# A change to a kernel

A Trainium2 kernel in Tile for eight cores. Each change is traced through the code before it is run; then its result is given, and at the end why.

## The inputs

From the reference program:

~~~python
D_MODEL = 1024
BATCH = 1
SEQ = 512
DEPTH = 1
CHUNK = 64
MIX_WIDTH = D_MODEL
CONV_W = MIX_WIDTH // 2
LRU_W = MIX_WIDTH - CONV_W
N_CONV_HEADS = 8
N_LRU_HEADS = 8
CONV_HD = CONV_W // N_CONV_HEADS
LRU_HD = LRU_W // N_LRU_HEADS
SHORT_CONV_K = 3
LRU_CONV_K = 4
LRU_C = 8.0
N_IN = 3 * CONV_W + 2 * LRU_W
PEER_HEADS = 8
PEER_TOPK = 16
N_KEYS = 128
N_EXPERTS = N_KEYS * N_KEYS
PEER_DK = 128
PEER_DK_HALF = PEER_DK // 2
PEER_BLOCK = 128
EPS = 1e-6
kernel_name = "hybrid_conv_rglru_peer_adaln_block"
_drawn_inputs = setup_float32
def setup_float32(seed: int = 0) -> dict:
    key = jax.random.key(0)
    ks = jax.random.split(key, 24)
    f32 = jnp.float32
    L = DEPTH
    def nrm(k, shape, scale):
        return jax.random.normal(k, shape, f32) * scale
    a8 = jax.random.uniform(ks[13], (L, N_LRU_HEADS, LRU_HD), f32, 0.9, 0.999)
    a_base = a8 ** (1.0 / LRU_C)
    lru_lambda = jnp.log(a_base) - jnp.log1p(-a_base)
    return {
        "x": nrm(ks[0], (BATCH, SEQ, D_MODEL), 1.0),
        "c": nrm(ks[1], (BATCH, D_MODEL), 1.0),
        "w_ada": nrm(ks[2], (L, D_MODEL, 6 * D_MODEL), 0.5 * D_MODEL ** -0.5),
        "b_ada": nrm(ks[3], (L, 6 * D_MODEL), 0.02),
        "norm1_g": 1.0 + nrm(ks[4], (L, D_MODEL), 0.02),
        "w_in": nrm(ks[5], (L, D_MODEL, N_IN), D_MODEL ** -0.5),
        "conv_a_w": nrm(ks[6], (L, SHORT_CONV_K, CONV_W), SHORT_CONV_K ** -0.5),
        "conv_b_w": nrm(ks[7], (L, LRU_CONV_K, LRU_W), LRU_CONV_K ** -0.5),
        "conv_b_b": nrm(ks[8], (L, LRU_W), 0.02),
        "w_r": nrm(ks[9], (L, N_LRU_HEADS, LRU_HD, LRU_HD), LRU_HD ** -0.5),
        "b_r": nrm(ks[10], (L, N_LRU_HEADS, LRU_HD), 0.02),
        "w_i": nrm(ks[11], (L, N_LRU_HEADS, LRU_HD, LRU_HD), LRU_HD ** -0.5),
        "b_i": nrm(ks[12], (L, N_LRU_HEADS, LRU_HD), 0.02),
        "lru_lambda": lru_lambda,
        "gn_a": 1.0 + nrm(ks[14], (L, CONV_W), 0.02),
        "gn_b": 1.0 + nrm(ks[15], (L, LRU_W), 0.02),
        "w_out": nrm(ks[16], (L, MIX_WIDTH, D_MODEL), MIX_WIDTH ** -0.5),
        "norm2_g": 1.0 + nrm(ks[17], (L, D_MODEL), 0.02),
        "w_q": nrm(ks[18], (L, D_MODEL, PEER_HEADS * PEER_DK), D_MODEL ** -0.5),
        "sub_keys": nrm(ks[19], (L, PEER_HEADS, 2, N_KEYS, PEER_DK_HALF), PEER_DK_HALF ** -0.5),
        "expert_u": nrm(ks[20], (L, N_EXPERTS, D_MODEL), D_MODEL ** -0.5),
        "expert_v": nrm(ks[21], (L, N_EXPERTS, D_MODEL), PEER_HEADS ** -0.5),
        "final_g": 1.0 + nrm(ks[22], (D_MODEL,), 0.02),
    }
def setup_float32(seed=0):
    import zlib
    import numpy as np
    out = dict(_drawn_inputs(seed))
    spreads = {}
    factors = {'norm1_g': 5.495,
     'conv_b_b': 3.281,
     'b_r': 53.912,
     'b_i': 48.931,
     'gn_a': 22.112,
     'gn_b': 53.321,
     'norm2_g': 29.417,
     'final_g': 22.299}
    for name, (base, spread) in spreads.items():
        noise = np.random.default_rng([zlib.crc32(name.encode()), seed]).standard_normal(out[name].shape)
        drawn = base * np.exp(spread * noise) if base else spread * noise
        out[name] = __import__('jax').numpy.asarray(drawn.astype(out[name].dtype))
    for name, factor in factors.items():
        out[name] = (out[name] * factor).astype(out[name].dtype)
    return out
def setup_inputs():
    return {k: jnp.asarray(v).astype(jnp.bfloat16) for k, v in setup_float32(0).items()}
~~~

## The kernel

This version passes the check below. Parts that the changes do not touch are left out, as marked.

~~~python
from concourse import mybir
import concourse.bass as bass
from concourse.masks import make_identity
ALL = ("core_a", "core_b", "hbm")
GROUPS = [list(range(8))]
BF = mybir.dt.bfloat16
HF = mybir.dt.float16
F32 = mybir.dt.float32
I32 = mybir.dt.int32
ACT = mybir.ActivationFunctionType
OP = mybir.AluOpType
AX = mybir.AxisListType
EPS = 1e-6
NEG = -3.0e38
def input_shard_spec():
    return {
        "w_ada": (None, None, ALL),
        "b_ada": (None, ALL),
        "conv_a_w": (None, None, ALL),
        "conv_b_w": (None, None, ALL),
        "conv_b_b": (None, ALL),
        "w_r": (None, ALL, None, None),
# ... lines 23 to 29 left out
def kernel(tc, ins, outs):
    nc = tc.nc
    V, S, T, G = nc.vector, nc.scalar, nc.tensor, nc.gpsimd
    def coll(dst, src, stream=None, **kw):
        with tc.collective(replica_groups=GROUPS, shared_outs=[dst], sems=1, stream=stream) as cc:
            (r,) = cc.sems
            inc = cc.remote_dma_broadcast_einops(dst, src, remote_sem=r, **kw)
            cc.wait_inc(r, inc, acquire=[dst])
    pid = nc.sync.partition_id()
    with tc.sbuf_pool(name="const", bufs=1) as cp, \
# ... lines 40 to 42 left out
        def pa(shape, dt):
            return pp.tile(shape, dt, tag="a", bufs=2, name="psa")
        def pb(shape, dt):
            return pp.tile(shape, dt, tag="b", bufs=2, name="psb")
        def pc(shape, dt):
            return pp.tile(shape, dt, tag="c", bufs=4, name="psc")
        def pu2(shape, dt):
            return pp.tile(shape, dt, tag="u", bufs=2, name="psu")
        idf = cp.tile([128, 128], F32, name="idf")
        make_identity(nc, idf[:])
        with tc.sbuf_pool(name="front", bufs=1) as fp:
            crow = fp.tile([9, 128], BF, name="crow")
            V.memset(crow[:], 0.0)
            nc.scalar.dma_start(out=crow[8:9, 64:128], in_=ins["lru_lambda"][0, :, :])
            nc.scalar.dma_start(out=crow[0:8, :], in_=ins["c"][0, :].rearrange("(k p) -> k p", p=128))
            rowsA = fp.tile([32, 128], BF, name="rowsA")
            V.memset(rowsA[:], 0.0)
            rowsB = fp.tile([16, 128], BF, name="rowsB")
            wri = fp.tile([128, 2, 64], BF, name="wri")
            cbr = fp.tile([128, 64], BF, name="cbr")
            fgrow = cp.tile([8, 128], BF, name="fgrow")
            sq, gq = nc.scalar, nc.gpsimd
            sq.dma_start(out=rowsA[0:6, :], in_=ins["b_ada"][0, :].rearrange("(k p) -> k p", p=128))
            sq.dma_start(out=rowsA[6:14, :], in_=ins["norm1_g"][0, :].rearrange("(k p) -> k p", p=128))
            gq.dma_start(out=rowsA[15:16, 64:128], in_=ins["b_r"][0, :, :])
            gq.dma_start(out=rowsA[16:17, 64:128], in_=ins["b_i"][0, :, :])
            gq.dma_start(out=rowsA[18:21, 0:64], in_=ins["conv_a_w"][0, :, :])
            gq.dma_start(out=rowsA[17:21, 64:128], in_=ins["conv_b_w"][0, :, :])
            gq.dma_start(out=rowsA[21:22, 64:128], in_=ins["conv_b_b"][:, :])
            gq.dma_start(out=wri[64:128, 0, :], in_=ins["w_r"][0, 0, :, :])
            gq.dma_start(out=wri[64:128, 1, :], in_=ins["w_i"][0, 0, :, :])
            gq.dma_start(out=cbr[64:65, :], in_=ins["conv_b_b"][:, :])
            gq.dma_start(out=rowsB[0:8, :], in_=ins["norm2_g"][0, :].rearrange("(k p) -> k p", p=128))
            gq.dma_start(out=rowsB[8:16, 0:64], in_=ins["gn_a"][0, :].rearrange("(k p) -> k p", p=64))
            gq.dma_start(out=rowsB[8:16, 64:128], in_=ins["gn_b"][0, :].rearrange("(k p) -> k p", p=64))
            gq.dma_start(out=fgrow[:], in_=ins["final_g"][:].rearrange("(k p) -> k p", p=128))
            queue = []
            def depend(late, early):
                tc.add_manual_dep(late.ins, early.ins.name,
                                  mybir.DependencyInfo(mybir.DependencyClass.Sync, mybir.DependencyReason.DATA), reason="throttle")
            def bulk(out, in_, window=5):
                d = nc.sync.dma_start(out=out, in_=in_)
                if len(queue) >= window:
                    tc.add_manual_dep(d.ins, queue[-window].ins.name,
                                      mybir.DependencyInfo(mybir.DependencyClass.Sync, mybir.DependencyReason.DATA), reason="throttle")
                queue.append(d)
                return d
            xt = fp.tile([128, 4, 1024], BF, name="xt")
            def loadx(lo):
                for tt in (lo, lo + 1):
                    bulk(xt[:, tt, :], ins["x"][0, tt * 128:(tt + 1) * 128, :])
            wada = wp.tile([128, 8, 768], BF, tag="w16", bufs=2, name="wada")
            for k in range(8):
                bulk(wada[:, k, :], ins["w_ada"][0, k * 128:(k + 1) * 128, :])
            win = fp.tile([128, 8, 5, 64], BF, name="win")
            secs = (1, 3, 2, 4, 0)
            def loadw(slot):
                bulk(win[:, :, slot, :], ins["w_in"][0, :, bass.ds(pid * 64 + secs[slot] * 512, 64)].rearrange("(k p) c -> p k c", p=128))
            loadx(0)
            for slot in (1, 0, 3, 2):
                loadw(slot)
            loadx(2)
            def uvtile(nm):
                return wp.tile([128, 1024], BF, tag="uv", bufs=16, name=nm)
            us = []
            xown = fp.tile([128, 2, 256], BF, name="xown")
            def loadu(n, win_=5):
                for i in range(len(us), n):
                    u = uvtile("u")
                    bulk(u[:], ins["expert_u"][0, i * 128:(i + 1) * 128, :], win_)
                    us.append(u)
            loadw(4)
            loadu(8)
            wout = wp.tile([128, 8, 1024], BF, tag="w16", bufs=2, name="wout")
            for hf in range(2):
                for q in range(4):
                    bulk(wout[hf * 64:(hf + 1) * 64, q * 2:(q + 1) * 2, :],
                         ins["w_out"][0, hf * 512 + q * 128:hf * 512 + (q + 1) * 128, :].rearrange("(r c) f -> c r f", c=64))
            keys = fp.tile([128, 4, 2, 2, 64], BF, name="keys")
            wq = wp.tile([128, 8, 1024], BF, tag="w16", bufs=2, name="wq")
            def loadug(lo, hi, gate):
                for i in range(lo, hi):
                    u = uvtile("u")
                    depend(bulk(u[:], ins["expert_u"][0, i * 128:(i + 1) * 128, :], 3), gate)
                    us.append(u)
            def loadwq(lo, hi, gate):
                for k in range(lo, hi):
                    d = bulk(wq[:, k, :], ins["w_q"][0, k * 128:(k + 1) * 128, :], 3)
                    depend(d, gate)
            if True:
                for hh in range(2):
                    for c in range(2):
                        d = bulk(keys[:, :, c, hh, :], ins["sub_keys"][0, hh * 4:(hh + 1) * 4, c, :, :].rearrange("h n d -> n h d"), 3)
            idh = cp.tile([128, 128], HF, name="idh")
            idb = cp.tile([128, 128], BF, name="idb")
            epst = cp.tile([128, 1], F32, name="epst")
            V.memset(epst[:], EPS)
            dum = cp.tile([128, 1], F32, name="dum")
            def preload(fn):
                S.activation(dum[:], epst[:], fn)
            preload(ACT.Tanh)
            ones = cp.tile([128, 256], BF, name="ones")
            V.memset(ones[:], 1.0)
            cin = fp.tile([128, 515], HF, name="cin")
            L = slice(64, 128)
            C = slice(0, 64)
            V.memset(cin[L, 0:3], 0.0)
            cina = fp.tile([128, 514], F32, name="cina")
            V.memset(cina[C, 0:2], 0.0)
            V.tensor_copy(idb[:], idf[:])
            V.tensor_copy(idh[:], idf[:])
            def warm(n):
                pw = pc([128, 256], F32)
                for _ in range(n):
                    T.matmul(pw[:], ones[:, 0:128], ones[:], start=True, stop=True)
            cT = pa([128, 10], BF)
            T.transpose(cT[:, 0:9], crow[:], idb[0:9, 0:9])
            ch = fp.tile([128, 8], F32, name="ch")
            V.tensor_scalar(ch[:], cT[:, 0:8], 0.5, None, OP.mult)
            cth = fp.tile([128, 8], F32, name="cth")
            S.activation(cth[:], cT[:, 0:8], ACT.Tanh, scale=0.5)
            lam = fp.tile([128, 1], F32, name="lam")[L, :]
            V.tensor_copy(lam, cT[L, 8:9])
            sm = fp.tile([128, 10], F32, name="sm")
            V.tensor_scalar(sm[L, 0:1], lam, -1.0, None, OP.mult)
            V.tensor_tensor(sm[L, 1:2], sm[L, 0:1], lam, OP.max)
            cact = fp.tile([128, 8], HF, name="cact")
# ... lines 170 to 174 left out
            mhalf = cp.tile([128, 1], F32, name="mhalf")
            V.memset(mhalf[:], -0.5)
            rT = pa([128, 32], BF)
            T.transpose(rT[:], rowsA[:], idb[0:32, 0:32])
            par = cp.tile([128, 32], F32, name="par")
# ... lines 180 to 186 left out
            sp, sn = sm[L, 8:9], sm[L, 9:10]
            V.tensor_copy(par[:], rT[:])
            cbh = fp.tile([128, 1], BF, name="cbh")
            V.tensor_copy(cbh[L, :], par[L, 21:22])
            hbp = pa([128, 2], F32)
            for w in range(2):
                T.matmul(hbp[L, w:w + 1], wri[L, w, :], cbh[L, :], start=True, stop=True)
            hb = fp.tile([128, 2], F32, name="hb")
            V.tensor_tensor(hb[L, :], hbp[L, :], par[L, 15:17], OP.add)
            V.tensor_scalar(hb[L, :], hb[L, :], 0.5, None, OP.mult)
            wg = fp.tile([128, 4, 2, 64], HF, name="wg")
            dg = fp.tile([128, 4, 64], HF, name="dg")
            da = fp.tile([128, 3, 64], F32, name="da")
            for t in range(4):
                V.tensor_scalar(wg[L, t, :, :], wri[L, :, :], par[L, 17 + t:18 + t], None, OP.mult)
                G.tensor_scalar(dg[L, t, :], idf[L, 64:128], par[L, 17 + t:18 + t], None, OP.mult)
                if t:
                    G.tensor_scalar(da[C, t - 1, :], idf[C, 0:64], par[C, 17 + t:18 + t], None, OP.mult)
            ss = fp.tile([128, 4], F32, name="ss")
            xn = fp.tile([128, 4, 1024], HF, name="xn")
            rs = fp.tile([128, 4], F32, name="rs")
            xnT = fp.tile([128, 8, 512], HF, name="xnT")
            def xsq(tt, eng):
                junk = fp.tile([128, 1024], BF, tag="junk", bufs=2, name="junk")
                if eng is S:
                    S.activation(junk[:], xt[:, tt, :], ACT.Square, accum_out=ss[:, tt:tt + 1])
                else:
                    V.scalar_tensor_tensor(junk[:], xt[:, tt, :], 1.0, xt[:, tt, :], OP.mult, OP.mult, accum_out=ss[:, tt:tt + 1])
            def xscale(tt, r):
                V.tensor_scalar(xn[:, tt, :], xt[:, tt, :], r, None, OP.mult)
            def xtr(tt):
                pt = pc([128, 8, 128], HF)
                for dt in range(8):
                    T.transpose(pt[:, dt, :], xn[:, tt, dt * 128:(dt + 1) * 128], idh[:])
                return pt
            def xev(tt, pt, eng):
                if eng is S:
                    S.activation(xnT[:, :, tt * 128:(tt + 1) * 128], pt[:], ACT.Copy)
                else:
                    V.tensor_copy(xnT[:, :, tt * 128:(tt + 1) * 128], pt[:])
            xsq(0, S)
            ps = pa([128, 6], F32)
            for j in range(6):
                for k in range(8):
                    T.matmul(ps[:, j:j + 1], wada[:, k, j * 128:(j + 1) * 128], cact[:, k:k + 1], start=(k == 0), stop=(k == 7))
            adaown = fp.tile([128, 6], F32, name="adaown")
            V.tensor_tensor(adaown[:], ps[:], par[:, 0:6], OP.add)
            ada = cp.tile([128, 8, 6], F32, name="ada")
            coll(ada[:], adaown[:], repeat="R p f -> S p R f")
            warm(8)
            xsq(1, V)
            S.activation(rs[:, 0:2], ss[:, 0:2], ACT.Sqrt, scale=1.0 / 1024, bias=epst[:])
            preload(ACT.Tanh)
            V.reciprocal(rs[:, 0:2], rs[:, 0:2])
            xscale(0, rs[:, 0:1])
            xscale(1, rs[:, 1:2])
            pt0 = xtr(0)
            pt1 = xtr(1)
            xev(0, pt0, V)
            xev(1, pt1, S)
            adaf = ada[:].rearrange("p r f -> p (r f)")
            sh1, sc1, g1c, sh2, sc2, g2c = (adaf[:, 8 * s:8 * s + 8] for s in range(6))
            UT = wp.tile([128, 8, 2048], BF, name="UT")
            ucount = [0]
            pend = []
            def ut(tag=None):
                i = ucount[0]
                ucount[0] += 1
                pt = (pc if tag == "c" else pu2)([128, 8, 128], BF)
                for dt in range(8):
                    T.transpose(pt[:, dt, :], us[i][:, dt * 128:(dt + 1) * 128], idb[:])
                pend.append((i, pt))
            def uc(eng):
                i, pt = pend.pop(0)
                if eng is S:
                    S.activation(UT[:, :, i * 128:(i + 1) * 128], pt[:], ACT.Copy)
                else:
                    V.tensor_copy(UT[:, :, i * 128:(i + 1) * 128], pt[:])
            def rsqrt(nm, src, scale, n):
                w = fp.tile([128, 2, n], F32, tag="rw" + nm, bufs=1, name="rw" + nm)
                V.tensor_scalar(w[:, 0, :], src, scale, EPS, OP.mult, OP.add)
                G.tensor_tensor(w[:, 1, :], w[:, 0, :], mhalf[:].to_broadcast([128, n]), OP.pow)
                return w[:, 1, :]
            A1 = cp.tile([128, 8], F32, name="A1")
            V.scalar_tensor_tensor(A1[:], sc1, 1.0, par[:, 6:14], OP.add, OP.mult)
            sh1h = cp.tile([128, 8], HF, name="sh1h")
            wins = fp.tile([128, 8, 5, 64], HF, name="wins")
            V.tensor_copy(sh1h[:], sh1)
            for lo in (0, 2):
                for k in range(8):
                    if k % 8 in (1, 4, 7):
                        S.activation(wins[:, k, lo:lo + 2, :], win[:, k, lo:lo + 2, :], ACT.Copy, scale=A1[:, k:k + 1])
                    else:
                        V.tensor_scalar(wins[:, k, lo:lo + 2, :], win[:, k, lo:lo + 2, :], A1[:, k:k + 1], None, OP.mult)
            for k in range(8):
                gw = G.tensor_scalar(wins[:, k, 4, :], win[:, k, 4, :], A1[:, k:k + 1], None, OP.mult)
            xsq(2, S)
            xsq(3, V)
            rsw = rsqrt("x", ss[:, 2:4], 1.0 / 1024, 2)
            gpid = nc.gpsimd.partition_id()
            for hh in range(2):
                for qd in range(4):
                    for t2 in range(2):
                        depend(G.dma_start(out=xown[qd * 32 + t2 * 16:qd * 32 + t2 * 16 + 16, hh, :],
                                    in_=ins["x"][0, bass.ds(gpid * 16 + (hh * 2 + t2) * 128, 16), qd * 256:(qd + 1) * 256]), gw)
            zb = fp.tile([128, 4], F32, name="zb")
            zbp = pa([128, 4], F32)
            for k in range(8):
# ... lines 295 to 301 left out
            HS = (slice(0, 256), slice(256, 512))
            def ft(nm, dt=F32, shape=(128, 512)):
                return fp.tile(list(shape), dt, name=nm)
# ... lines 305 to 311 left out
            g1b = ft("g1b", F32, (128, 256))
            def zmm(h, lo):
                z = pc([128, 256], F32)
                for k in range(8):
                    T.matmul(z[:], wins[:, k, lo:lo + 2, :].rearrange("p a b -> p (a b)"), xnT[:, k, HS[h]], start=(k == 0), stop=(k == 7))
                return z
            def gates_mm(h):
                ri = pc([128, 2, 256], F32)
                for w in range(2):
                    for t in range(4):
                        T.matmul(ri[L, w, :], wg[L, t, w, :], cin[L, 256 * h + t:256 * h + t + 256], start=(t == 0), stop=(t == 3))
                xp = pa([128, 256], F32)
                for t in range(4):
                    T.matmul(xp[L, :], dg[L, t, :], cin[L, 256 * h + t:256 * h + t + 256], start=(t == 0), stop=False)
                T.matmul(xp[L, :], cbr[64:65, :], ones[64:65, :], start=False, stop=True)
                return ri, xp
            def ga_tr(h, ri):
                S.activation(tr[L, HS[h]], ri[L, 0, :], ACT.Tanh, scale=0.5, bias=hb[L, 0:1])
                S.activation(ti[L, HS[h]], ri[L, 1, :], ACT.Tanh, scale=0.5, bias=hb[L, 1:2])
            def ga_av(h):
                S.activation(av[L, HS[h]], tr[L, HS[h]], ACT.Exp, scale=sn, bias=sn)
                S.activation(th[L, HS[h]], tr[L, HS[h]], ACT.Tanh, scale=sp, bias=sp)
            def ga_gt(h):
                S.activation(gt[L, HS[h]], gp[L, HS[h]], ACT.Tanh, scale=0.7978845608028654 * 0.044715)
            def gate_dve(h, xp):
                V.scalar_tensor_tensor(iu[L, HS[h]], ti[L, HS[h]], 1.0, xp[L, :], OP.add, OP.mult)
                V.tensor_tensor(m2[L, HS[h]], av[L, HS[h]], av[L, HS[h]], OP.mult)
                V.scalar_tensor_tensor(m2[L, HS[h]], m2[L, HS[h]], 1.0, th[L, HS[h]], OP.add, OP.mult)
            def ev_cin(h, z1):
                V.tensor_scalar(cin[L, 3 + 256 * h:259 + 256 * h], z1[L, :], zb[L, 0:1], None, OP.add)
            def ev_gc(h, z1):
                S.activation(gc[C, HS[h]], z1[C, :], ACT.Identity, bias=zb[C, 0:1])
            def ev_gr(h, z2):
                V.tensor_scalar(gr[L, HS[h]], z2[L, :], zb[L, 1:2], None, OP.add)
            def ev_sq(h, z2):
                S.activation(gp[L, HS[h]], z2[L, :], ACT.Square, bias=zb[L, 1:2])
            def ev_gp(h):
                V.scalar_tensor_tensor(gp[L, HS[h]], gp[L, HS[h]], 1.0 / 0.044715, gr[L, HS[h]], OP.add, OP.mult)
            def ev_cina(h, z2):
                V.scalar_tensor_tensor(cina[C, 2 + 256 * h:258 + 256 * h], z2[C, :], zb[C, 1:2], gc[C, HS[h]], OP.add, OP.mult)
            def zcmm(h):
                zc = pc([64, 2, 256], F32)
                for k in range(8):
                    T.matmul(zc[:, 0, :], wins[:, k, 4, :], xnT[:, k, HS[h]], start=(k == 0), stop=(k == 7))
                for t in range(3):
                    T.matmul(zc[:, 1, :], da[C, t, :], cina[C, 256 * h + t:256 * h + t + 256], start=(t == 0), stop=(t == 2))
                return zc
            def ev_gt(h):
                V.scalar_tensor_tensor(gt[L, HS[h]], gt[L, HS[h]], 1.0, gr[L, HS[h]], OP.add, OP.mult)
            def msqrt(h):
                S.activation(m2[L, HS[h]], m2[L, HS[h]], ACT.Sqrt, scale=0.25)
            def ev_z3(h, zc):
                S.activation(z3s[C, HS[h]], zc[:, 0, :], ACT.Identity, bias=zb[C, 2:3])
            def lru_end(h, zc):
                V.tensor_tensor(iu[L, HS[h]], iu[L, HS[h]], m2[L, HS[h]], OP.mult)
                V.tensor_tensor_scan(hs[L, HS[h]], av[L, HS[h]], iu[L, HS[h]], 0.0 if h == 0 else hs[L, 255:256], OP.mult, OP.add)
                V.tensor_tensor(Y[C, HS[h]], zc[:, 1, :], z3s[C, HS[h]], OP.mult)
                V.scalar_tensor_tensor(Y[L, HS[h]], hs[L, HS[h]], 0.5, gt[L, HS[h]], OP.mult, OP.mult)
            def ynorm_a(h):
                yt = pa([128, 256], F32)
                for t in range(2):
                    tt = h * 2 + t
                    T.transpose(yt[:, t * 128:(t + 1) * 128], Y[:, tt * 128:(tt + 1) * 128], idf[:])
                return yt
            def ynorm_s(h, yt):
                ysq = fp.tile([128, 256], F32, tag="ysq", bufs=2, name="ysq")
                S.activation(ysq[:], yt[:], ACT.Square)
                return ysq
            def ynorm_r(h, ysq):
                ys = fp.tile([128, 4], F32, tag="ys", bufs=2, name="ys")
                V.tensor_reduce(out=ys[:], in_=ysq[:].rearrange("p (a b) -> p a b", b=64), axis=AX.X, op=OP.add)
                if h == 0:
                    return rsqrt("y", ys[:], 1.0 / 64, 4)
                S.activation(ys[:], ys[:], ACT.Sqrt, scale=1.0 / 64, bias=epst[:])
                V.reciprocal(ys[:], ys[:])
                return ys[:]
            def ynorm_b(h, yt, rv):
                g = V.tensor_tensor(yn[:, HS[h]].rearrange("p (a b) -> p a b", b=64), yt[:].rearrange("p (a b) -> p a b", b=64),
                                    rv.unsqueeze(2).to_broadcast([128, 4, 64]), OP.mult)
                coll(yr[:, HS[h]], yn[:, HS[h]], stream="pf"[h], rearrange="R (S p) f -> S (R p) f", sizes=dict(S=8))
                return g
            x1 = ft("x1", F32, (128, 2, 256))
            h2s = [cp.tile([128, 8, 32], HF, name="h2_%d" % h) for h in range(2)]
            H = wp.tile([128, 2, 8, 8, 32], HF, name="H")
            x1F = cp.tile([128, 4, 128], F32, name="x1F")
            def yback(h):
                yT = pa([128, 2, 8, 16], HF)
                for t in range(2):
                    tt = h * 2 + t
                    T.transpose(yT[:, t, :, :].rearrange("p r q -> p (r q)"), yr[:, tt * 128:(tt + 1) * 128], idh[:])
                yTs = fp.tile([128, 8, 2, 16], HF, name="yTs%d" % h)
                V.tensor_tensor(yTs[:].rearrange("p r t q -> p t r q"), yT[:],
                                par2[:, 8:16].unsqueeze(1).unsqueeze(3).to_broadcast([128, 2, 8, 16]), OP.mult)
                return yTs
            def mix_out(h, yTs):
# ... lines 407 to 414 left out
                s2 = fp.tile([128, 1], F32, name="s2_%d" % h)
                jk2 = fp.tile([128, 256], BF, tag="jk2", bufs=1, name="jk2")
                S.activation(jk2[:], x1[:, h, :], ACT.Square, accum_out=s2[:])
                return s2
            def norm2(h, s2):
                sps = pa([128, 1], F32)
                T.matmul(sps[:], pair[:].rearrange("p a b -> p (a b)"), s2[:], start=True, stop=True)
                return sps
            def norm2b(h, sps):
                if h == 0:
                    r2 = fp.tile([128, 1], F32, name="r2")
                    S.activation(r2[:], sps[:], ACT.Sqrt, scale=1.0 / 1024, bias=epst[:])
                    V.reciprocal(r2[:], r2[:])
                    r2 = r2[:]
                else:
                    r2 = rsqrt("n", sps[:], 1.0 / 1024, 1)
                xn2 = fp.tile([128, 256], HF, tag="xn2", bufs=2, name="xn2")
                V.tensor_scalar(xn2[:], x1[:, h, :], r2, None, OP.mult)
                return xn2
            def h2_t(h, xn2):
                pT = pa([128, 2, 4, 32], HF)
                for j in range(2):
                    T.transpose(pT[:, j, :, :].rearrange("p a b -> p (a b)"), xn2[:, j * 128:(j + 1) * 128], idh[:])
                return pT
            def h2_e(h, pT):
                hv = fp.tile([128, 4, 2, 32], F32, tag="hv", bufs=1, name="hv")
                V.tensor_tensor(hv[:], pT[:].rearrange("p j a b -> p a j b"),
                                A2[:].rearrange("p (a j) -> p a j", j=2).unsqueeze(3).to_broadcast([128, 4, 2, 32]), OP.mult)
                g = V.tensor_tensor(h2s[h][:], hv[:].rearrange("p a j b -> p (a j) b"), sh2.unsqueeze(2).to_broadcast([128, 8, 32]), OP.add)
                coll(H[:, h, :, :, :].rearrange("p r d t -> p r (d t)"), h2s[h][:].rearrange("p d t -> p (d t)"), stream="pf"[h], repeat="R p f -> S p R f")
                return g
            z1a = zmm(0, 0)
            ev_cin(0, z1a)
            ev_gc(0, z1a)
            z2a = zmm(0, 2)
            ri0, xp0 = gates_mm(0)
            ev_sq(0, z2a)
            ev_gr(0, z2a)
            ev_gp(0)
            ev_cina(0, z2a)
            ga_tr(0, ri0)
            xscale(2, rsw[:, 0:1])
            xscale(3, rsw[:, 1:2])
            pt2 = xtr(2)
            pt3 = xtr(3)
            xev(2, pt2, V)
            ga_av(0)
            ga_gt(0)
            xev(3, pt3, S)
            z1b = zmm(1, 0)
            ev_cin(1, z1b)
            zc0 = zcmm(0)
            z2b = zmm(1, 2)
            gate_dve(0, xp0)
            ri1, xp1 = gates_mm(1)
            msqrt(0)
            ev_gt(0)
            ev_gr(1, z2b)
            ev_z3(0, zc0)
            ev_gc(1, z1b)
            ev_sq(1, z2b)
            lru_end(0, zc0)
            yt0 = ynorm_a(0)
            ev_gp(1)
            ev_cina(1, z2b)
            ga_tr(1, ri1)
            ysq0 = ynorm_s(0, yt0)
            ga_av(1)
            ga_gt(1)
            zc1 = zcmm(1)
            ut()
            rows2 = pc([128, 16], BF)
            T.transpose(rows2[:], rowsB[:], idb[0:16, 0:16])
            par2 = cp.tile([128, 16], F32, name="par2")
            rv0 = ynorm_r(0, ysq0)
            gate_dve(1, xp1)
            msqrt(1)
            ev_z3(1, zc1)
            uc(S)
            ev_gt(1)
            gy0 = ynorm_b(0, yt0, rv0)
            loadwq(0, 3, gy0)
            lru_end(1, zc1)
            gps = pc([128, 256], F32)
            for j in range(2):
                for qd in range(4):
                    T.matmul(gps[qd * 32:(qd + 1) * 32, j * 128:(j + 1) * 128], g1c[:, qd * 2 + j:qd * 2 + j + 1].to_broadcast([128, 32]),
                             idf[:], start=True, stop=True, skip_group_check=True, tile_position=(0, qd * 32))
            ut()
            yt1 = ynorm_a(1)
            ysq1 = ynorm_s(1, yt1)
            rv1 = ynorm_r(1, ysq1)
            gy1 = ynorm_b(1, yt1, rv1)
            loadwq(3, 8, gy1)
            S.activation(g1b[:], gps[:], ACT.Copy)
            uc(V)
            ut()
            ut()
            uc(S)
            uc(S)
            id2 = cp.tile([128, 64], BF, name="id2")
            id4 = cp.tile([128, 32], F32, name="id4")
            pair = cp.tile([128, 4, 32], F32, name="pair")
            V.tensor_copy(par2[:], rows2[:])
            with nc.allow_low_precision("one-hot sums are exact"):
                V.tensor_reduce(out=id4[:], in_=idf[:].rearrange("a (r p) -> a p r", p=32), axis=AX.X, op=OP.add)
                V.tensor_copy(pair[:], id4[:].unsqueeze(1).to_broadcast([128, 4, 32]))
                V.tensor_reduce(out=id2[:], in_=idf[:].rearrange("a (r p) -> a p r", p=64), axis=AX.X, op=OP.add)
            A2 = cp.tile([128, 8], F32, name="A2")
            V.scalar_tensor_tensor(A2[:], sc2, 1.0, par2[:, 0:8], OP.add, OP.mult)
            yT0 = yback(0)
            s20 = mix_out(0, yT0)
            ut()
            sps0 = norm2(0, s20)
            xn20 = norm2b(0, sps0)
            uc(S)
            ut()
            pT0 = h2_t(0, xn20)
            gh0 = h2_e(0, pT0)
            loadug(8, 11, gh0)
            yT1 = yback(1)
            uc(V)
            preload(ACT.Gelu)
            s21 = mix_out(1, yT1)
# ... lines 539 to 550 left out
            blk = cp.tile([128, 8, 16], F32, name="blk")
            oneh8 = cp.tile([8, 8, 16], F32, name="oneh8")
            gFs = cp.tile([128, 2, 128], F32, name="gFs")
            g2row = cp.tile([8, 128], F32, name="g2row")
            fgr = cp.tile([8, 128], F32, name="fgr")
# ... lines 556 to 564 left out
            keyT = cp.tile([128, 8, 128], BF, name="keyT")
            kp = pa([128, 8, 128], BF)
            kv = keys[:].rearrange("n a c h d -> n (a c) (h d)")
            for s in range(8):
                T.transpose(kp[:, s, :], kv[:, s, :], idb[:])
            V.tensor_copy(keyT[:], kp[:])
            iotan = cp.tile([128, 128], I32, name="iotan")
            G.iota(iotan[:], pattern=[[1, 128]], base=0, channel_multiplier=0)
            iotab = cp.tile([128, 128], BF, name="iotab")
            code = cp.tile([128, 54], I32, name="code")
# ... lines 575 to 579 left out
            selw = cp.tile([128, 240], BF, name="selw")
            G.memset(selw[:], 0.0)
            mask2 = cp.tile([128, 2], BF, name="mask2")
# ... lines 583 to 585 left out
            qpad = cp.tile([128, 8, 2, 64], HF, name="qpad")
            G.memset(qpad[:], 0.0)
            qps = [pa([128, 8, 64], F32) for _ in range(2)]
            for k in range(8):
                for hh in range(2):
                    for h in range(2):
                        c0 = hh * 64 + h * 32
                        T.matmul(qps[hh][c0:c0 + 32, :, :].rearrange("p a b -> p (a b)"), h2s[h][:, k, :], wq[:, k, hh * 512:(hh + 1) * 512],
                                 start=(k == 0), stop=(k == 7), skip_group_check=True, tile_position=(0, c0))
            V.tensor_copy(iotab[:], iotan[:])
            V.tensor_copy(qpad[0:64, :, 0, :], qps[0][0:64, :, :])
            S.activation(qpad[64:128, :, 1, :], qps[1][64:128, :, :], ACT.Copy)
            warm(4)
            qTs = [pa([128, 4, 128], HF) for _ in range(2)]
            for s in range(8):
                T.transpose(qTs[s // 4][:, s % 4, :], qpad[:, s, :, :].rearrange("p a b -> p (a b)"), idh[:])
            qbd = cp.tile([128, 8, 128], HF, name="qbd")
            V.tensor_copy(qbd[:, 0:4, :], qTs[0][:])
            S.activation(qbd[:, 4:8, :], qTs[1][:], ACT.Copy)
        with tc.sbuf_pool(name="back", bufs=1, reuse_waits="tile") as bp:
            vs = []
            vdma = []
            for i in range(16):
                v = uvtile("v")
                d = nc.sync.dma_start(out=v[:], in_=ins["expert_v"][0, i * 128:(i + 1) * 128, :])
                vs.append(v)
                vdma.append(d)
            act = bp.tile([128, 16, 8, 4, 16], BF, name="act")
            def uphase(h, lo, hi):
                for ip in range(lo, hi):
                    pu = pc([128, 2, 256], F32)
                    for n in range(2):
                        i = ip * 2 + n
                        while ucount[0] <= i:
                            ut()
                            uc(S)
                        for dt in range(8):
                            mm = T.matmul(pu[:, n, :], UT[:, dt, i * 128:(i + 1) * 128], H[:, h, :, dt, :], start=(dt == 0), stop=(dt == 7))
                    if h == 0 and ip == 4:
                        depend(vdma[0], mm)
                    S.activation(act[:, ip * 2:ip * 2 + 2, :, 2 * h:2 * h + 2, :].rearrange("p i r t q -> p i r (t q)"),
                                 pu[:].rearrange("p i (r t) -> p i r t", r=8), ACT.Gelu)
            pk = bp.tile([128, 8, 128], F32, name="pk")
# ... lines 629 to 635 left out
            top = bp.tile([128, 8, 16], F32, name="top")
            def topk(dst, src, shape, tag, segs):
                for s0 in range(0, segs, 2):
                    tmp = {}
                    for s in (s0, s0 + 1):
                        V.max(dst[:, s, 0:8], src[:, s, :])
                    for s in (s0, s0 + 1):
                        tmp[s] = bp.tile(shape, F32, tag=tag, bufs=2, name=tag)
                        V.match_replace(tmp[s][:], dst[:, s, 0:8], src[:, s, :], NEG)
                    for s in (s0, s0 + 1):
                        V.max(dst[:, s, 8:16], tmp[s][:])
            topk(top, pk, [128, 128], "pk2", 8)
            tv = bp.tile([128, 4, 2, 16], F32, name="tv")
            V.tensor_scalar(tv[:].bitcast(I32).rearrange("p a b c -> p (a b c)"), top[:].bitcast(I32).rearrange("p a b -> p (a b)"), ~0x7F, None, OP.bitwise_and)
            tii = bp.tile([128, 128], I32, name="tii")
            V.tensor_scalar(tii[:], top[:].bitcast(I32).rearrange("p a b -> p (a b)"), 0x7F, None, OP.bitwise_and)
            tib = bp.tile([128, 4, 2, 16], BF, name="tib")
            V.tensor_copy(tib[:].rearrange("p a b c -> p (a b c)"), tii[:])
            cand = bp.tile([128, 4, 54], F32, name="cand")
# ... lines 655 to 662 left out
            cpk = bp.tile([128, 4, 54], F32, name="cpk")
            V.scalar_tensor_tensor(cpk[:].bitcast(I32), cand[:].bitcast(I32), ~0xFF,
                                   code[:].unsqueeze(1).to_broadcast([128, 4, 54]), OP.bitwise_and, OP.bitwise_or)
            best = bp.tile([128, 4, 16], F32, name="best")
            topk(best, cpk, [128, 54], "cpk2", 4)
            bi = best[:].bitcast(I32).rearrange("p a b -> p (a b)")
            bv = bp.tile([128, 4, 16], F32, name="bv")
            V.tensor_scalar(bv[:].bitcast(I32).rearrange("p a b -> p (a b)"), bi, ~0xFF, None, OP.bitwise_and)
            be = bp.tile([128, 4, 16], F32, name="be")
# ... lines 672 to 674 left out
            bs = bp.tile([128, 4], F32, name="bs")
            V.tensor_reduce(out=bs[:], in_=be[:], axis=AX.X, op=OP.add)
            V.reciprocal(bs[:], bs[:])
            val = bp.tile([128, 3, 64], BF, name="val")
            V.tensor_tensor(val[:, 2, :].rearrange("p (a b) -> p a b", a=4), be[:], bs[:].unsqueeze(2).to_broadcast([128, 4, 16]), OP.mult)
            rq = bp.tile([128, 2, 64], I32, name="rq")
            V.tensor_scalar(rq[:, 0, :], bi, 4, 15, OP.logical_shift_right, OP.bitwise_and)
            V.tensor_scalar(rq[:, 1, :], bi, 15, None, OP.bitwise_and)
            rqb = bp.tile([128, 2, 64], BF, name="rqb")
            V.tensor_copy(rqb[:], rq[:])
            ohs = []
            for w in range(2):
                oh = bp.tile([128, 64, 16], BF, name="oh%d" % w)
# ... lines 688 to 697 left out
            vpad = bp.tile([128, 3, 2, 64], BF, name="vpad")
# ... lines 699 to 706 left out
            sel = bp.tile([128, 3, 64], F32, name="sel")
            V.tensor_copy(sel[:], sp3[:])
            selb = bp.tile([128, 64], BF, name="selb")
# ... lines 710 to 712 left out
            def onehots(tt):
                oa = bp.tile([128, 16, 128], BF, tag="oa", bufs=2, name="oa")
                ob = bp.tile([128, 16, 128], BF, tag="ob", bufs=2, name="ob")
                gs = bp.tile([128, 8, 16, 16], BF, tag="gs", bufs=2, name="gs")
                gst[tt] = (oa, ob, gs)
                for q8 in range(2):
                    t0 = tt * 16 + q8 * 8
                    if not (tt == 0 and q8 == 0):
                        G.tensor_tensor(ob[:, q8 * 8:(q8 + 1) * 8, :], iotab[:].unsqueeze(1).to_broadcast([128, 8, 128]),
                                        selb[:, t0:t0 + 8].unsqueeze(2).to_broadcast([128, 8, 128]), OP.subtract)
            def gates(tt, q4):
# ... lines 724 to 738 left out
                if q4 == 3:
                    GG = bp.tile([128, 8, 16, 16], BF, tag="GG", bufs=2, name="GG")
# ... lines 741 to 761 left out
            def mkcoef(tt):
                coef = bp.tile([128, 16, 8, 16], BF, tag="coef", bufs=2, name="coef")
                V.tensor_tensor(coef[:], act[:, :, :, tt, :], GGs[tt][:].rearrange("p r i q -> p i r q"), OP.mult)
                return coef
            prts = {}
            fst = {}
            def fin_a(tt):
                pf = pa([128, 128], F32)
                prt = prts[tt]
                for j in range(8):
                    T.matmul(pf[:], selw[:, 112 - 16 * j:240 - 16 * j], prt[:, j * 128:(j + 1) * 128], start=(j == 0), stop=(j == 7))
                xf = bp.tile([128, 128], F32, tag="xf", bufs=2, name="xf")
                V.tensor_tensor(xf[:], pf[:], gFs[:, 0, :], OP.mult)
                V.tensor_tensor(xf[:], xf[:], x1F[:, tt, :], OP.add)
                jk = bp.tile([128, 128], F32, tag="jk", bufs=2, name="jk")
                sf = bp.tile([128, 1], F32, tag="sf", bufs=2, name="sf")
                S.activation(jk[:], xf[:], ACT.Square, accum_out=sf[:])
                fst[tt] = (xf, sf)
            def fin_b(tt):
                xf, sf = fst[tt]
                pr = pa([128, 1], F32)
                T.matmul(pr[:], blk[:].rearrange("p a b -> p (a b)"), sf[:], start=True, stop=True)
                rf = bp.tile([128, 1], F32, tag="rf", bufs=2, name="rf")
                S.activation(rf[:], pr[:], ACT.Sqrt, scale=1.0 / 1024, bias=epst[:])
                V.reciprocal(rf[:], rf[:])
                of = bp.tile([128, 128], BF, tag="of", bufs=2, name="of")
                V.scalar_tensor_tensor(of[:], xf[:], rf[:], gFs[:, 1, :], OP.mult, OP.mult)
                og = bp.tile([128, 1024], BF, tag="og", bufs=2, name="og")
                coll(og[:], of[:], stream="f", repeat="R (j p) f -> S (R p) (j f)", sizes=dict(j=8))
                nc.sync.dma_start(out=outs[0][0, tt * 128:(tt + 1) * 128, :], in_=og[:])
            def send(part, pv, hf, prt, tt):
                c = slice(hf * 512, hf * 512 + 512)
                if tt < 3:
                    (V.tensor_copy if hf == 0 else (lambda o, i_: S.activation(o, i_, ACT.Copy)))(part[:, c], pv[hf][:])
                else:
                    V.tensor_copy(part[:, hf * 512:hf * 512 + 256], pv[hf][:, 0:256])
                    S.activation(part[:, hf * 512 + 256:hf * 512 + 512], pv[hf][:, 256:512], ACT.Copy)
                    coll(prt[:, c], part[:, c], stream="pf"[hf], rearrange="R (S p) f -> S (R p) f", sizes=dict(S=8))
            coef = mkcoef(0)
            for tt in range(4):
                pv = [pc([128, 512], F32) for _ in range(2)]
                part = bp.tile([128, 1024], BF, tag="part", bufs=2, name="part")
                prt = bp.tile([128, 1024], BF, tag="prt", bufs=2, name="prt")
# ... lines 805 to 832 left out
~~~

## The check

Each version is built for the chip and then run in the instruction-level simulator with its race detector on. The run must end, and the outputs must be finite and agree with the reference within bounds. A version can fail by a data race, a semaphore race, a deadlock, NaN or inf, wrong values, a read of memory that it has not written, or a refusal by the build. The simulator fills memory that was never written with NaN and refuses most reads of bytes that still belong to an earlier tile. Tile gives a tile its slot at its first write; tiles of one tag take their slots in the order in which the code first writes them, while other ready work may be reordered; a deadlock over slots is found when the kernel is built.

## Change 1, to the kernel above

~~~diff
--- before.py
+++ after.py
@@ -77,11 +77,14 @@
             gq.dma_start(out=rowsB[8:16, 64:128], in_=ins["gn_b"][0, :].rearrange("(k p) -> k p", p=64))
             gq.dma_start(out=fgrow[:], in_=ins["final_g"][:].rearrange("(k p) -> k p", p=128))
             queue = []
+            gates_on = []
             def depend(late, early):
                 tc.add_manual_dep(late.ins, early.ins.name,
                                   mybir.DependencyInfo(mybir.DependencyClass.Sync, mybir.DependencyReason.DATA), reason="throttle")
             def bulk(out, in_, window=5):
                 d = nc.sync.dma_start(out=out, in_=in_)
+                for gd in gates_on:
+                    depend(d, gd)
                 if len(queue) >= window:
                     tc.add_manual_dep(d.ins, queue[-window].ins.name,
                                       mybir.DependencyInfo(mybir.DependencyClass.Sync, mybir.DependencyReason.DATA), reason="throttle")
@@ -99,9 +102,8 @@
             def loadw(slot):
                 bulk(win[:, :, slot, :], ins["w_in"][0, :, bass.ds(pid * 64 + secs[slot] * 512, 64)].rearrange("(k p) c -> p k c", p=128))
             loadx(0)
-            for slot in (1, 0, 3, 2):
+            for slot in (1, 0):
                 loadw(slot)
-            loadx(2)
             def uvtile(nm):
                 return wp.tile([128, 1024], BF, tag="uv", bufs=16, name=nm)
             us = []
@@ -111,13 +113,6 @@
                     u = uvtile("u")
                     bulk(u[:], ins["expert_u"][0, i * 128:(i + 1) * 128, :], win_)
                     us.append(u)
-            loadw(4)
-            loadu(8)
-            wout = wp.tile([128, 8, 1024], BF, tag="w16", bufs=2, name="wout")
-            for hf in range(2):
-                for q in range(4):
-                    bulk(wout[hf * 64:(hf + 1) * 64, q * 2:(q + 1) * 2, :],
-                         ins["w_out"][0, hf * 512 + q * 128:hf * 512 + (q + 1) * 128, :].rearrange("(r c) f -> c r f", c=64))
             keys = fp.tile([128, 4, 2, 2, 64], BF, name="keys")
             wq = wp.tile([128, 8, 1024], BF, tag="w16", bufs=2, name="wq")
             def loadug(lo, hi, gate):
@@ -129,10 +124,6 @@
                 for k in range(lo, hi):
                     d = bulk(wq[:, k, :], ins["w_q"][0, k * 128:(k + 1) * 128, :], 3)
                     depend(d, gate)
-            if True:
-                for hh in range(2):
-                    for c in range(2):
-                        d = bulk(keys[:, :, c, hh, :], ins["sub_keys"][0, hh * 4:(hh + 1) * 4, c, :, :].rearrange("h n d -> n h d"), 3)
             idh = cp.tile([128, 128], HF, name="idh")
             idb = cp.tile([128, 128], BF, name="idb")
             epst = cp.tile([128, 1], F32, name="epst")
@@ -151,9 +142,9 @@
             V.memset(cina[C, 0:2], 0.0)
             V.tensor_copy(idb[:], idf[:])
             V.tensor_copy(idh[:], idf[:])
-            def warm(n):
-                pw = pc([128, 256], F32)
-                for _ in range(n):
+            def warm(n, tag="u"):
+                pw = (pc if tag == "c" else pu2)([128, 256], F32)
+                for _ in range(2 * n):
                     T.matmul(pw[:], ones[:, 0:128], ones[:], start=True, stop=True)
             cT = pa([128, 10], BF)
             T.transpose(cT[:, 0:9], crow[:], idb[0:9, 0:9])
@@ -191,6 +182,7 @@
             hbp = pa([128, 2], F32)
             for w in range(2):
                 T.matmul(hbp[L, w:w + 1], wri[L, w, :], cbh[L, :], start=True, stop=True)
+            warm(2)
             hb = fp.tile([128, 2], F32, name="hb")
             V.tensor_tensor(hb[L, :], hbp[L, :], par[L, 15:17], OP.add)
             V.tensor_scalar(hb[L, :], hb[L, :], 0.5, None, OP.mult)
@@ -230,10 +222,26 @@
                 for k in range(8):
                     T.matmul(ps[:, j:j + 1], wada[:, k, j * 128:(j + 1) * 128], cact[:, k:k + 1], start=(k == 0), stop=(k == 7))
             adaown = fp.tile([128, 6], F32, name="adaown")
-            V.tensor_tensor(adaown[:], ps[:], par[:, 0:6], OP.add)
+            gada = V.tensor_tensor(adaown[:], ps[:], par[:, 0:6], OP.add)
             ada = cp.tile([128, 8, 6], F32, name="ada")
             coll(ada[:], adaown[:], repeat="R p f -> S p R f")
-            warm(8)
+            gates_on.append(gada)
+            for slot in (3, 2):
+                loadw(slot)
+            loadx(2)
+            gates_on.clear()
+            loadw(4)
+            loadu(8)
+            wout = wp.tile([128, 8, 1024], BF, tag="w16", bufs=2, name="wout")
+            for hf in range(2):
+                for q in range(4):
+                    bulk(wout[hf * 64:(hf + 1) * 64, q * 2:(q + 1) * 2, :],
+                         ins["w_out"][0, hf * 512 + q * 128:hf * 512 + (q + 1) * 128, :].rearrange("(r c) f -> c r f", c=64))
+            if True:
+                for hh in range(2):
+                    for c in range(2):
+                        d = bulk(keys[:, :, c, hh, :], ins["sub_keys"][0, hh * 4:(hh + 1) * 4, c, :, :].rearrange("h n d -> n h d"), 3)
+            warm(6)
             xsq(1, V)
             S.activation(rs[:, 0:2], ss[:, 0:2], ACT.Sqrt, scale=1.0 / 1024, bias=epst[:])
             preload(ACT.Tanh)
@@ -242,8 +250,7 @@
             xscale(1, rs[:, 1:2])
             pt0 = xtr(0)
             pt1 = xtr(1)
-            xev(0, pt0, V)
-            xev(1, pt1, S)
+            warm(3)
             adaf = ada[:].rearrange("p r f -> p (r f)")
             sh1, sc1, g1c, sh2, sc2, g2c = (adaf[:, 8 * s:8 * s + 8] for s in range(6))
             UT = wp.tile([128, 8, 2048], BF, name="UT")
@@ -262,33 +269,29 @@
                     S.activation(UT[:, :, i * 128:(i + 1) * 128], pt[:], ACT.Copy)
                 else:
                     V.tensor_copy(UT[:, :, i * 128:(i + 1) * 128], pt[:])
+            rlast = [None]
             def rsqrt(nm, src, scale, n):
                 w = fp.tile([128, 2, n], F32, tag="rw" + nm, bufs=1, name="rw" + nm)
                 V.tensor_scalar(w[:, 0, :], src, scale, EPS, OP.mult, OP.add)
-                G.tensor_tensor(w[:, 1, :], w[:, 0, :], mhalf[:].to_broadcast([128, n]), OP.pow)
+                rlast[0] = G.tensor_tensor(w[:, 1, :], w[:, 0, :], mhalf[:].to_broadcast([128, n]), OP.pow)
                 return w[:, 1, :]
             A1 = cp.tile([128, 8], F32, name="A1")
             V.scalar_tensor_tensor(A1[:], sc1, 1.0, par[:, 6:14], OP.add, OP.mult)
             sh1h = cp.tile([128, 8], HF, name="sh1h")
             wins = fp.tile([128, 8, 5, 64], HF, name="wins")
             V.tensor_copy(sh1h[:], sh1)
-            for lo in (0, 2):
+            def wscale(lo):
                 for k in range(8):
-                    if k % 8 in (1, 4, 7):
+                    if k in (1, 4, 7):
                         S.activation(wins[:, k, lo:lo + 2, :], win[:, k, lo:lo + 2, :], ACT.Copy, scale=A1[:, k:k + 1])
                     else:
                         V.tensor_scalar(wins[:, k, lo:lo + 2, :], win[:, k, lo:lo + 2, :], A1[:, k:k + 1], None, OP.mult)
+            xev(0, pt0, V)
+            wscale(0)
+            xev(1, pt1, S)
+            wscale(2)
             for k in range(8):
                 gw = G.tensor_scalar(wins[:, k, 4, :], win[:, k, 4, :], A1[:, k:k + 1], None, OP.mult)
-            xsq(2, S)
-            xsq(3, V)
-            rsw = rsqrt("x", ss[:, 2:4], 1.0 / 1024, 2)
-            gpid = nc.gpsimd.partition_id()
-            for hh in range(2):
-                for qd in range(4):
-                    for t2 in range(2):
-                        depend(G.dma_start(out=xown[qd * 32 + t2 * 16:qd * 32 + t2 * 16 + 16, hh, :],
-                                    in_=ins["x"][0, bass.ds(gpid * 16 + (hh * 2 + t2) * 128, 16), qd * 256:(qd + 1) * 256]), gw)
             zb = fp.tile([128, 4], F32, name="zb")
             zbp = pa([128, 4], F32)
             for k in range(8):
@@ -449,58 +452,69 @@
             z2a = zmm(0, 2)
             ri0, xp0 = gates_mm(0)
             ev_sq(0, z2a)
+            xsq(2, S)
+            xsq(3, V)
+            rsw = rsqrt("x", ss[:, 2:4], 1.0 / 1024, 2)
+            rsgate = rlast[0]
+            gpid = nc.gpsimd.partition_id()
+            for hh in range(2):
+                for qd in range(4):
+                    for t2 in range(2):
+                        depend(G.dma_start(out=xown[qd * 32 + t2 * 16:qd * 32 + t2 * 16 + 16, hh, :],
+                                    in_=ins["x"][0, bass.ds(gpid * 16 + (hh * 2 + t2) * 128, 16), qd * 256:(qd + 1) * 256]), rsgate)
             ev_gr(0, z2a)
             ev_gp(0)
             ev_cina(0, z2a)
             ga_tr(0, ri0)
+            ga_av(0)
+            ga_gt(0)
             xscale(2, rsw[:, 0:1])
             xscale(3, rsw[:, 1:2])
             pt2 = xtr(2)
             pt3 = xtr(3)
+            zc0 = zcmm(0)
+            gate_dve(0, xp0)
+            ev_gt(0)
             xev(2, pt2, V)
-            ga_av(0)
-            ga_gt(0)
-            xev(3, pt3, S)
+            xev(3, pt3, V)
+            msqrt(0)
+            ev_z3(0, zc0)
             z1b = zmm(1, 0)
+            z2b = zmm(1, 2)
+            lru_end(0, zc0)
             ev_cin(1, z1b)
-            zc0 = zcmm(0)
-            z2b = zmm(1, 2)
-            gate_dve(0, xp0)
+            yt0 = ynorm_a(0)
             ri1, xp1 = gates_mm(1)
-            msqrt(0)
-            ev_gt(0)
             ev_gr(1, z2b)
-            ev_z3(0, zc0)
             ev_gc(1, z1b)
             ev_sq(1, z2b)
-            lru_end(0, zc0)
-            yt0 = ynorm_a(0)
+            ysq0 = ynorm_s(0, yt0)
+            rv0 = ynorm_r(0, ysq0)
             ev_gp(1)
             ev_cina(1, z2b)
             ga_tr(1, ri1)
-            ysq0 = ynorm_s(0, yt0)
             ga_av(1)
             ga_gt(1)
             zc1 = zcmm(1)
+            warm(3)
+            gy0 = ynorm_b(0, yt0, rv0)
+            loadwq(0, 3, gy0)
+            gate_dve(1, xp1)
+            ev_gt(1)
+            msqrt(1)
+            ev_z3(1, zc1)
+            lru_end(1, zc1)
             ut()
+            ut()
+            uc(S)
             rows2 = pc([128, 16], BF)
             T.transpose(rows2[:], rowsB[:], idb[0:16, 0:16])
             par2 = cp.tile([128, 16], F32, name="par2")
-            rv0 = ynorm_r(0, ysq0)
-            gate_dve(1, xp1)
-            msqrt(1)
-            ev_z3(1, zc1)
-            uc(S)
-            ev_gt(1)
-            gy0 = ynorm_b(0, yt0, rv0)
-            loadwq(0, 3, gy0)
-            lru_end(1, zc1)
             gps = pc([128, 256], F32)
             for j in range(2):
                 for qd in range(4):
                     T.matmul(gps[qd * 32:(qd + 1) * 32, j * 128:(j + 1) * 128], g1c[:, qd * 2 + j:qd * 2 + j + 1].to_broadcast([128, 32]),
                              idf[:], start=True, stop=True, skip_group_check=True, tile_position=(0, qd * 32))
-            ut()
             yt1 = ynorm_a(1)
             ysq1 = ynorm_s(1, yt1)
             rv1 = ynorm_r(1, ysq1)
@@ -595,7 +609,7 @@
             V.tensor_copy(iotab[:], iotan[:])
             V.tensor_copy(qpad[0:64, :, 0, :], qps[0][0:64, :, :])
             S.activation(qpad[64:128, :, 1, :], qps[1][64:128, :, :], ACT.Copy)
-            warm(4)
+            warm(2)
             qTs = [pa([128, 4, 128], HF) for _ in range(2)]
             for s in range(8):
                 T.transpose(qTs[s // 4][:, s % 4, :], qpad[:, s, :, :].rearrange("p a b -> p (a b)"), idh[:])
~~~

### Trace

1. The hunks, in order.
 - `gates_on` list; `bulk` adds a Sync dependency on every member of it.
 - The loads of win slots 3, 2 and 4, `loadx(2)`, `loadu(8)`, `wout` and `keys` move from before `idh` to after the ada collective. Slots 3, 2 and `loadx(2)` are gated on `gada`.
 - `warm` goes from PSUM tag "c" to tag "u" and runs `2 * n` matmuls. There are new calls after `hbp` and before `adaf`, and one after `zcmm(1)`. `warm(8)` becomes `warm(6)` and `warm(4)` becomes `warm(2)`.
 - `xev(0)` and `xev(1)` move behind `A1`; the wins loop becomes `wscale(lo)`.
 - `rsqrt` records its Pool instruction in `rlast`. `xsq(2)`, `xsq(3)`, `rsw`, `gpid` and the `xown` DMAs move after `ev_sq(0)`, gated by `rsgate`.
 - The z, gate, LRU and norm sequence is reordered (tags "a", "c", "u").

2. Names. `loadu` uses `us` and `uvtile`, both defined before the moved call. `wout` is a local assigned before `mix_out` is called. `rsw` is assigned before `xscale(2, rsw[:, 0:1])`. `gada` and `rlast[0]` hold engine instructions, the same kind of object as the old `gw` passed to `depend`. `ones` has its memset before the first `warm(2)`. Lines 295 to 301 are left out, so a use of `gpid` or `rsw` there cannot be seen.

3. Tag "w16", two slots. `wq = wp.tile(...)` now stands before `wout = wp.tile(...)`. Does `wq` take the second slot? The slot comes at the first write, and those writes run `wada` (k = 0), `wout` (hf = 0, q = 0), then `wq` in `loadwq(0, 3, gy0)`. So `wada` takes slot 0, `wout` slot 1, and `wq` waits for `wada`. Its last printed reader is the `ps` matmul j=5, k=7, which `gada` follows and which comes earlier than `gy0`. No cycle.

4. The gate on `gada`. The sync queue first carries two x loads, eight wada loads and win slots 1 and 0; slots 3 and 2 then wait for `gada`. `gada` reads `ps` (wada, cact) and `par` (rowsA, loaded on the scalar and gpsimd queues). Does any of these need a load behind the gate? `cT` comes from `crow` on the scalar queue, `xsq(0, S)` reads only `xt[:, 0, :]`, and `rsqrt` is not used before it. The cact lines 170 to 174 are left out, though the printed inputs of that stretch come from `crow`. The window dependency points to `queue[-5]`, always an earlier load: for slot 3 the queue holds 12 loads, so it points at wada k=5. `gates_on.clear()` runs after `loadx(2)`, so four loads carry the gate. All edges point backwards.

5. Readers of the moved loads. `win` slots 2 and 3 are read by `wscale(2)`, slot 4 by the Pool loop, `xt[:, 2:4]` by the late `xsq` calls, `us` by `ut`, and `keys` by the `kp` transposes. Each follows its load in the code, under the same name, so the tracked dependency orders it. Had `xsq(1, V)` needed the gated half of x, it would still come later; it needs tile 1 from `loadx(0)`.

6. PSUM tag "u", two slots. `pw` is [128,256] F32, 1 KiB, in a slot of one bank, and has no reader, so its release follows its matmuls. Each matmul is start and stop alone, and nothing reads the sums. Can a `pw` wait for a `uc` written after it? Before the first `ut` only `pw` tiles occupy the tag. Then `ut, ut, uc` leaves one pending, `uc(V)` zero, `ut, ut, uc, uc` zero, `ut, uc, ut, uc(V)` zero. Lines 539 to 550 are left out and may hold further pairs. On the printed lines `pend` is empty at the last `warm(2)`, and `uphase` pairs each `ut` with one `uc`. No printed line forms a blocked slot.

7. Tag "c", four slots, by order of first write, the slots numbered on the assumption that they come free in that same order: pt0(0), pt1(1), z1a(2), z2a(3), ri0(0), pt2(1), pt3(2), zc0(3), z1b(0), z2b(1), ri1(2), zc1(3), rows2(0), gps(1).
 - ri0 waits for `xev(0)`; pt2 for `xev(1)`; pt3 for `ev_cin(0)` and `ev_gc(0)`.
 - zc0 waits for z2a's `ev_sq`, `ev_gr` and `ev_cina`, all written before `zcmm(0)`.
 - z1b waits for `ga_tr(0)`; z2b for `xev(2)`; ri1 for `xev(3)`, now moved ahead of `zmm(1, 0)`.
 - zc1 waits for `ev_z3(0)` and `lru_end(0)`; rows2 for `ev_cin(1)`, `ev_gc(1)`; gps for `ev_cina(1)`.
 Every releasing read is earlier in the code than the new first write.

8. Tag "a", two slots. `yt0` now comes before `xp1`. Does `xp1` wait on `ynorm_b(0)`, which follows it? With xp0 in one slot, yt0 takes the other from `zbp` (its readers sit in left-out lines before). xp1 takes xp0's slot, freed by `gate_dve(0)`, already written. yt1 takes yt0's, freed by `ynorm_b(0)`; yback(0) takes xp1's, freed by `gate_dve(1)`. The order holds.

9. Data through the reordered chain.
 - `gates_mm(1)` reads cin columns 256 to 514: `ev_cin(0)` wrote 3 to 258 and `ev_cin(1)` 259 to 514, both before.
 - `zcmm(0)` reads xnT columns 0 to 255 (`xev(0)`, `xev(1)`) and cina 0 to 257 (memset and `ev_cina(0)`).
 - `zmm(1, 0)` needs `xev(2)` and `xev(3)`; both precede it.
 - `gate_dve(0)` reads ti, av, th after `ga_tr` and `ga_av`; `msqrt(0)` follows it; `lru_end(0)` reads m2, gt after `ev_gt(0)` and z3s after `ev_z3(0)`. For h=1, `ev_gt(1)`, `msqrt(1)` and `ev_z3(1)` precede `lru_end(1)`, whose scan seed `hs[L, 255:256]` is written.
 - `ev_cina(1)` reads gc after `ev_gc(1)`; `ga_gt(1)` reads gp after `ev_gp(1)`.

10. Engine legality and collectives. `xev(3, pt3, V)` is a PSUM read by VectorE into SBUF; the Trainium skill's PSUM page allows it, and bars GpSimd, which gets no new PSUM operand here. In `zc` the first group has stopped before the second's start, and that start clears bits rather than data, so `zc[:, 0, :]` survives. `xown` DMAs wait on `rsgate`, which depends on `ss[:, 2:4]`; no printed input of that chain needs `xown`. Collective order stays ada, y0, y1, h0, on the same streams and buffers on each core.

11. Weighing. No fault was found. The riskiest new access is the last `warm(2)` and its kin taking "u" slots shared with `ut`; the balanced `ut`/`uc` sequence closes it on the printed lines. Next is `wq` against `wout`, closed by the order of first writes. The forecast is a pass, with residual risk in left-out lines.

Verdict before the run: it passes the check (chance of passing: 86 in 100).

### Result

The version passed the check.

## Why change 1 passed

A near version read memory that it had not written, or went out of bounds:

~~~text
concourse.bass_interp.WorkerFailure: Worker process crashed during simulation: 1 (exit code 1), 2 (exit code 1), 3 (exit code 1), 4 (exit code 1), 5 (exit code 1), 6 (exit code 1), 7 (exit code 1), 8 (exit code 1)
Worker 1 raised RuntimeError: Attempt to read data for sbuf tensor cin_165 (id: 24) accessed memory that's partially uninitialized
(The other workers' errors are in this exception's `raised`, and on stderr.)
~~~

From that version to this one:

~~~diff
--- before.py
+++ after.py
@@ -482,8 +482,8 @@
             z1b = zmm(1, 0)
             z2b = zmm(1, 2)
+            lru_end(0, zc0)
+            ev_cin(1, z1b)
+            yt0 = ynorm_a(0)
             ri1, xp1 = gates_mm(1)
-            lru_end(0, zc0)
-            yt0 = ynorm_a(0)
-            ev_cin(1, z1b)
             ev_gr(1, z2b)
             ev_gc(1, z1b)
~~~

The pass holds most narrowly at `cin`. `gates_mm(1)` reads `cin[L, 256 * h + t:256 * h + t + 256]` for t = 0 to 3, which is columns 256 to 514. `ev_cin(0)` writes 3 to 258, and `ev_cin(1)` writes 259 to 514. The passing version traces `ev_cin(1, z1b)` before `ri1, xp1 = gates_mm(1)`, so the matmuls depend on that write.

The near version issued `gates_mm(1)` first and `ev_cin(1, z1b)` three lines later. Tile builds dependencies from the accesses traced so far, so nothing made those reads wait for a later write. Columns 256 to 258 were written and 259 to 514 were not, which matches "partially uninitialized" and the name `cin_165`. The message names no reader; `gates_mm` is the only printed reader of `cin`, and its h = 0 matmuls read columns 0 to 258, all written by then, which leaves the h = 1 matmuls. The rule comes from the code order together with the message: a read must follow its write in the code.

The other moves keep the same property. `zmm(1, 0)` follows `xev(2)` and `xev(3)`, and `lru_end(0)` follows `msqrt(0)`, `ev_gt(0)` and `ev_z3(0)`. The slots of tag "w16" hold as well, since `wout` is first written before `wq`. A chip run was not run.

The trace in hindsight. The forecast was right. Step 9 decided it: it set `gates_mm(1)`'s columns 256 to 514 against both `ev_cin` writes.

Step 4 is false in its order, "two x loads, eight wada loads", and so in "for slot 3 the queue holds 12 loads, so it points at wada k=5". The code queues eight wada loads, then two x loads, then slots 1 and 0. Of the 12, `queue[-5]` is the eighth, wada k=7. The conclusion, an earlier load, stands.

Step 7 is false where it calls `xev(3)` "now moved ahead of `zmm(1, 0)`": it stood ahead of that call before the change too. The wait that it names for ri1 is right.

Steps 2, 4, 6 and 8 met left-out lines; the pass settles their doubts about slots, names and inputs for this version in the simulator. Step 11 ranked `warm` on tag "u" as riskiest, whereas the near version broke at the order in step 9.

To carry over. When a change reorders calls to helper functions that share a tile, compute the columns each call reads and check that the call writing each of them stands earlier in the code, the overlap of h = 0 and h = 1 included.
